# A change to a kernel

A Trainium2 kernel in Tile. Each change is traced through the code before it is run; then its result is given, and at the end why.

## The inputs

From the reference program:

~~~python
D_MODEL = 1024
BATCH = 1
SEQ = 512
DEPTH = 2
N_A_LAYERS = DEPTH // 2
N_B_LAYERS = DEPTH - N_A_LAYERS
A_HEADS = 16
A_HEAD_DIM = D_MODEL // A_HEADS
A_QKV_WIDTH = 3 * A_HEADS * A_HEAD_DIM
Q_BLOCK = 128
B_GROUPS = ((128, 1), (512, 4), (2048, 16))
B_N_GROUPS = len(B_GROUPS)
B_HEADS_PER_GROUP = 8
B_HEAD_DIM = 64
B_WINDOW_STEPS = 128
B_Q_WIDTH = B_N_GROUPS * B_HEADS_PER_GROUP * B_HEAD_DIM
B_OUT_WIDTH = B_HEADS_PER_GROUP * B_HEAD_DIM
B_KV_WIDTH = 2 * B_Q_WIDTH
ALIBI_TOTAL_HEADS = B_N_GROUPS * B_HEADS_PER_GROUP
D_FF = 2816
CONV_WIDTH = 3
RMS_EPS = 1e-6
CHUNK = 64
N_EVEN = (DEPTH + 1) // 2
N_ODD = DEPTH // 2
EPS = 1e-6
ROPE_THETA = 10000.0
GM_GROUPS = 4
GM_GROUP_DIM = 128
GM_WIDTH = GM_GROUPS * GM_GROUP_DIM
GM_BLOCK = 128
MLA_HEADS = 8
MLA_Q_RANK = 384
MLA_KV_RANK = 256
MLA_NOPE = 64
MLA_ROPE = 32
MLA_V = 64
MLA_QK = MLA_NOPE + MLA_ROPE
ATTN_BLOCK = 128
EVEN_IN = 2 * GM_WIDTH + MLA_Q_RANK + MLA_KV_RANK + MLA_ROPE
RET_HEADS = 4
def setup_inputs(seed=0):
    out = dict(first_inputs(seed))
    for name, value in second_inputs(seed + 1).items():
        if name != "x":
            out[name + "_2"] = value
    return out
def setup_inputs(seed=0):
    import zlib
    import numpy as np
    out = dict(_drawn_inputs(seed))
    spreads = {}
    factors = {'mla_q_a_norm_2': 4.993,
     'mla_kv_a_norm_2': 3.434,
     'mla_q_norm_2': 4.904,
     'mla_k_norm_2': 5.011,
     'gm_v_norm_2': 3.221,
     'gm_b_s_2': 2.843,
     'ret_out_norm_2': 3.09}
    for name, (base, spread) in spreads.items():
        noise = np.random.default_rng([zlib.crc32(name.encode()), seed]).standard_normal(out[name].shape)
        drawn = base * np.exp(spread * noise) if base else spread * noise
        out[name] = __import__('jax').numpy.asarray(drawn.astype(out[name].dtype))
    for name, factor in factors.items():
        out[name] = (out[name] * factor).astype(out[name].dtype)
    return out
~~~

## The kernel

This version passes the check below. Parts that the changes do not touch are left out, as marked.

~~~python
import math
from contextlib import ExitStack
import numpy as np
import concourse.bass as bass
import concourse.tile as tile
from concourse import mybir
F32 = mybir.dt.float32
F32R = mybir.dt.float32r
BF16 = mybir.dt.bfloat16
AF = mybir.ActivationFunctionType
ALU = mybir.AluOpType
AX = mybir.AxisListType
P = 128
T = 512
NT = T // P
D = 1024
KD = D // P
EPS = 1e-6
NEG = -1.0e30
DFF = 2816
KF = DFF // P
CHUNK = 1024
B_ORDER = [((0, 1), (0, 2)), ((1, 1), (1, 2)), ((0, 0), (1, 0))]
B_ORDER += [((2, 0), (3, 0)), ((2, 1), (2, 2)), ((3, 1), (3, 2))]
B_FILL = [5.2] * 4 + [7.8] * 4 + [5.2] * 2 + [3.5] * 6 + [2.6] * 8 + [5.2] * 4 + [2.6] * 4
class Plan:
    def __init__(self, nc, pool, raws, splits):
        self.nc, self.pool = nc, pool
        self.raws, self.splits = raws, splits
        self.order, self.at, self.loaded, self.done = [], 0, 0, 0
        self.raw, self.parts = {}, {}
    def add(self, key, ap, kt, cols, gain=None, k0=0):
        kc = max(1, CHUNK // cols)
        for k0 in range(k0, kt, kc):
            k1 = min(kt, k0 + kc)
            self.order.append(((key, k0), ap[:, k0 * cols : k1 * cols], k1 - k0, cols, gain))
    def _load(self, i):
        _, ap, kc, cols, _ = self.order[i]
        t = self.pool.tile([P, CHUNK], F32, tag="raw", name=f"raw{i}", bufs=self.raws)
        self.nc.sync.dma_start(out=t[:, : kc * cols], in_=ap)
        self.raw[i] = t
    def _split(self, i):
        (_, k0), _, kc, cols, gain = self.order[i]
        n = kc * cols
        raw = self.raw.pop(i)
        hi = self.pool.tile([P, CHUNK], F32R, tag="whi", name=f"whi{i}", bufs=self.splits)
        lo = self.pool.tile([P, CHUNK], F32R, tag="wlo", name=f"wlo{i}", bufs=self.splits)
        if gain is None:
            self.nc.scalar.copy(hi[:, :n], raw[:, :n])
            self.nc.vector.tensor_sub(lo[:, :n], raw[:, :n], hi[:, :n].bitcast(F32))
        else:
            for k in range(kc):
                c = slice(k * cols, (k + 1) * cols)
# ... lines 54 to 60 left out
    def load(self, i):
        while self.loaded < min(len(self.order), i + 1, self.done + self.raws):
            self._load(self.loaded)
            self.loaded += 1
    def ahead(self, i, splits=None):
        n = len(self.order)
        while self.done < min(n, i + (splits or self.splits)):
            self.load(self.done + self.raws)
            self._split(self.done)
            self.done += 1
        self.load(self.done + self.raws)
    def take(self, key, k0):
        i = self.at
        assert self.order[i][0] == (key, k0), (self.order[i][0], (key, k0))
        self.ahead(i)
        self.at += 1
        hi, lo, kc, cols = self.parts.pop(i)
        return [
            (hi[:, k * cols : (k + 1) * cols], lo[:, k * cols : (k + 1) * cols]) for k in range(kc)
        ]
class Kernel:
    def __init__(self, ctx, tc, a, out, stop=None):
        self.ctx, self.tc, self.nc, self.a, self.out = ctx, tc, tc.nc, a, out
        self.stop = stop
    def ps(self, tag, name):
        return self.psum.tile([P, T], F32, tag=tag, name=name, bufs=4)
    def mm3(self, out, w, x, start, stop):
        mm = self.nc.tensor.matmul
        mm(out, w[0], x[0], start=start, stop=False)
        mm(out, w[0], x[1], start=False, stop=False)
        mm(out, w[1], x[0], start=False, stop=stop)
    def split(self, hi, lo, src):
        self.nc.scalar.copy(hi, src)
        self.nc.vector.tensor_sub(lo, src, hi.bitcast(F32))
    def vec(self, name, k=0, n=1):
        if name == "fg":
            return self.fg[:, k : k + n]
        at, _ = VEC[name]
        return self.vecs[:, at + k : at + k + n]
    def proj(self, key, kt, cols, rhs, evac, hooks=None, widths=None):
        widths = widths or [P] * (cols // P)
        pss = [self.ps("pj", f"pj_{key}_{i}") for i in range(len(widths))]
        yield from self.rows(key, pss, widths, 0, kt, kt, cols, rhs, evac, hooks)
    @staticmethod
    def take_out(evac, pss, i):
        if i < len(pss) - 1:
            next(evac, None)
        else:
            for _ in evac:
                pass
# ... lines 111 to 128 left out
    def proj_tok(self, key, kt, cols, lhs, evac, hooks=None, toks=None, tag="pj"):
        pss = [self.ps(tag, f"pt_{key}_{i}") for i in range(NT)]
        toks = toks or [slice(t * P, (t + 1) * P) for t in range(NT)]
        kc = max(1, CHUNK // cols)
        out = evac(pss)
# ... lines 134 to 140 left out
                    mm = self.nc.tensor.matmul
                    o = pss[t][:, :cols]
                    mm(o, x[0], w[0], start=(k == 0), stop=False)
                    mm(o, x[0], w[1], start=False, stop=False)
                    mm(o, x[1], w[0], start=False, stop=(k == kt - 1))
                    if k == kt - 1:
                        self.take_out(out, pss, t)
                    yield 0.65 * cols / T
            if hooks and k0 in hooks:
                hooks[k0]()
    def run(self, gen, every=4):
        for n, _ in enumerate(gen):
            if n % every == every - 1:
                self.idle()
    def flush(self):
        while self.pending:
            self.idle()
    @staticmethod
    def drive(main, fill):
        gate, ended = None, False
        def step():
            nonlocal gate, ended
            gate = None
            try:
                v = next(fill)
            except StopIteration:
                ended = True
                return 0.0
            if callable(v):
                gate, v = v, 0.0
            return v
        got = 0.0
        for need in main:
            if callable(need):
                while not need():
                    assert not ended and (gate is None or gate())
                    got += step()
                continue
            got -= need
            while not ended and got < 0 and (gate is None or gate()):
                got += step()
            if ended or got < 0:
                got = 0.0
        while not ended:
            assert gate is None or gate()
            step()
    @staticmethod
    def chain(*gens):
        for g in gens:
            yield from g
    def idle(self):
        if self.pending:
            try:
                next(self.pending[0])
            except StopIteration:
                self.pending.pop(0)
    def new_norm(self, two=False):
        self.acc = self.xp.tile([P, T], F32, tag="acc", name=self.nm("acc"))
        if two:
            self.acc2 = self.xp.tile([P, T], F32, tag="rsb", name=self.nm("acc2"))
        self.xh = self.xp.tile([P, KD, T], F32R, tag="xh", name=self.nm("xh"))
        self.xl = self.xp.tile([P, KD, T], F32R, tag="xl", name=self.nm("xl"))
    def nm(self, s):
        self.n += 1
        return f"{s}_{self.n}"
    def x_ready(self, j, gain):
        if gain == "end":
            self.nc.gpsimd.dma_start(out=self.out[j * P : (j + 1) * P, :], in_=self.x[:, j, :])
            return
        self.x_parts(j, gain)
        self.x_squares(j, gain)
    def x_parts(self, j, gain):
        xj, hi, lo = self.x[:, j, :], self.xh[:, j, :], self.xl[:, j, :]
        if gain is None:
            self.split(hi, lo, xj)
            return
        g = self.vec(gain, j)
        self.nc.scalar.activation(hi, xj, AF.Copy, scale=g)
        self.nc.vector.scalar_tensor_tensor(
            out=lo, in0=xj, scalar=g, in1=hi.bitcast(F32), op0=ALU.mult, op1=ALU.subtract
        )
    def x_squares(self, j, gain):
# ... lines 223 to 225 left out
        if gain == "fg":
            sums.append((self.acc2, self.vec("fin", j)))
        for acc, scale in sums:
            if j == 0:
                nc.scalar.activation(acc, xj, AF.Square, scale=scale)
            else:
                sq = self.xp.tile([P, T], F32, tag="sq", name=self.nm("sq"))
                nc.scalar.activation(sq, xj, AF.Square, scale=scale)
                nc.vector.tensor_add(acc, acc, sq)
    def sum_cols(self, acc, name):
        ps = self.ps("ax", name)
        for t in range(NT):
            self.nc.tensor.matmul(
                ps[:, t : t + 1], acc[:, t * P : (t + 1) * P], self.ones[:, 0:1],
                start=True, stop=True,
            )
        return ps[:, :NT]
    def rsqrt(self, out, src, scale, shape):
        ms = self.sp.tile(list(shape), F32, tag="ms", name=self.nm("ms"))
        self.nc.vector.tensor_scalar(ms, src, scale, EPS, op0=ALU.mult, op1=ALU.add)
        n = math.prod(shape[1:])
        self.nc.gpsimd.tensor_tensor(out, ms, self.mhalf[:, :n], op=ALU.pow)
    def norm_cols(self):
        self.rsc = self.sp.tile([P, NT], F32, tag="rsc", name=self.nm("rsc"))
        self.rsqrt(self.rsc, self.sum_cols(self.acc, self.nm("ssc")), 1.0 / D, (P, NT))
    def spread(self, cols, out):
        ps = self.ps("ax", self.nm("spread"))
        for t in range(NT):
            self.nc.tensor.matmul(
                ps[:, t * P : (t + 1) * P], cols[:, t : t + 1].to_broadcast([P, P]), self.ident,
                start=True, stop=True,
            )
        self.nc.scalar.copy(out, ps)
    def norm_rows(self):
        self.rsb = self.xp.tile([P, T], F32, tag="rsb", name=self.nm("rsb"))
        self.spread(self.rsc, self.rsb)
    def add_to_x(self, j, ps):
        self.nc.vector.tensor_add(self.x[:, j, :], self.x[:, j, :], ps)
    def build(self):
        nc, tc, ctx, a = self.nc, self.tc, self.ctx, self.a
        self.n, self.pending = 0, []
        pool = lambda name, **k: ctx.enter_context(tc.tile_pool(name=name, bufs=1, **k))
        self.cp, self.xp = pool("const"), pool("xp")
        self.sp = ctx.enter_context(tc.tile_pool(name="small", bufs=3))
        wp = pool("w")
        self.psum = pool("psum", space=bass.MemoryType.PSUM)
        self.plan = Plan(nc, wp, 3, 3)
        cp = self.cp
        self.x = self.xp.tile([P, KD, T], F32, name="x")
        self.vecs = cp.tile([P, a["vecs"].shape[1]], F32, name="vecs")
        nc.sync.dma_start(out=self.vecs, in_=a["vecs"])
        self.ident = cp.tile([P, P], F32, name="ident")
        nc.gpsimd.dma_start(out=self.ident, in_=a["ident"])
        self.identb = cp.tile([P, P], BF16, name="identb")
        nc.vector.tensor_copy(self.identb, self.ident)
        self.ones = cp.tile([P, 1], F32, name="ones")
        nc.vector.memset(self.ones, 1.0)
        self.mhalf = cp.tile([P, 64], F32, name="mhalf")
        nc.vector.memset(self.mhalf, -0.5)
        self.fg = cp.tile([P, KD], F32, name="fg")
        nc.vector.tensor_mul(self.fg, self.vec("fin", 0, KD), self.vec("nm0", 0, KD))
        add = self.plan.add
        add("a_v0", a["a_v"][0], KD, 512)
# ... lines 289 to 293 left out
        self.plan_ffn("up0", "dn0")
        kv, mix = lambda k: self.vec("kv", k), lambda k: self.vec("mix1", k)
        add_v = lambda g: add(f"b_v{g}", a["b_v"][g], KD, 512, kv)
        def add_qk(pairs):
            name = "".join(f"{p}{g}" for p, g in pairs)
            for n, gain in (("q", mix), ("k", kv)):
                add(f"b_{n}{name}", a[f"b_{n}"][B_ORDER.index(pairs)], KD, 256, gain)
# ... lines 301 to 321 left out
        for h in range(4):
            if h > 1:
                self.plan_odd_out(h - 2)
            for n in "qk":
                add(f"o_{n}{h}", a[f"o_{n}"][h], KD, 256)
            add(f"o_v{h}", a["o_v"][h], KD, 512)
# ... lines 328 to 365 left out
    def finish(self):
        for j in range(KD):
            self.nc.sync.dma_start(out=self.out[j * P : (j + 1) * P, :], in_=self.x[:, j, :])
    def plan_out(self, name, kt, late):
        ap = self.a[name]
        for g in range(2):
            self.plan.add(f"{name}{g}", ap[g], kt - late, 256)
        for g in range(2):
            self.plan.add(f"{name}{g}", ap[g], kt, 256, k0=kt - late)
        for g in range(2, 4):
            self.plan.add(f"{name}{g}", ap[g], kt, 256)
    def out_proj(self, name, kt, late, o, gain):
        def evac(g):
            def f(pss):
                for i, ps in enumerate(pss):
                    self.add_to_x(2 * g + i, ps)
                    self.x_ready(2 * g + i, gain)
                    yield
            return f
        pss = {g: [self.ps("pj", f"{name}_{g}_{i}") for i in range(2)] for g in range(2)}
        def part(g, k0, k1):
            yield from self.rows(
                f"{name}{g}", pss[g], [P, P], k0, k1, kt, 256, lambda k, f: o(k), evac(g)
            )
        def first():
            for g in range(2):
                yield from part(g, 0, kt - late)
        def rest():
            for g in range(2):
                yield from part(g, kt - late, kt)
            for g in range(2, 4):
                yield from self.proj(f"{name}{g}", kt, 256, lambda k, f: o(k), evac(g))
        return first(), rest()
    def xrhs(self, k, f=0):
        return self.xh[:, k, :], self.xl[:, k, :]
    def attend(self, pool, name, pairs, score, value, out, step, ready, early=None, rows=None):
        nc = self.nc
        PT, Ps = {}, {}
        def scores(p, qi):
            n = (qi + 1) * P
            scs = [self.ps("ax", f"asc{name}{p}_{qi}_{h}") for h in range(2)]
            for h in range(2):
                score(p, h, qi, scs[h])
            m = self.sp.tile([P, 2], F32, tag="am", name=self.nm("am"))
            l = self.sp.tile([P, 2], F32, tag="al", name=self.nm("al"))
            scale = rows(p, qi) if rows else None
            for h in range(2):
                pt = pool.tile([P, T], F32, tag=f"ap{h}", name=f"ap{name}{p}_{qi}_{h}", bufs=2)
                c = slice(h, h + 1)
                nc.vector.tensor_reduce(m[:, c], scs[h][:, :n], axis=AX.X, op=ALU.max, negate=True)
                if rows:
                    nc.vector.tensor_mul(m[:, c], m[:, c], scale[:, c])
                nc.scalar.activation(
                    pt[:, :n], scs[h][:, :n], AF.Exp, bias=m[:, c], accum_out=l[:, c],
                    scale=scale[:, c] if rows else 1.0,
                )
                Ps[p, qi, h] = pt
            r = self.sp.tile([P, 2], F32, tag="ar", name=self.nm("ar"))
# ... lines 424 to 427 left out
        def turn(p, qi):
            if qi == 0:
                PT[p] = pool.tile([P, 20, P], F32, tag="apt", name=f"apt_{name}{p}")
# ... lines 431 to 433 left out
                tp = self.ps("ax", f"atp{name}{p}_{qi}_{h}")
# ... lines 435 to 448 left out
        def values(p):
            pv = self.ps("ax", f"apv{name}{p}")
            pt = PT.pop(p)
            for kj in range(NT):
                for h in range(2):
                    b = 16 - 4 * kj if h else 5 * kj
                    nc.tensor.matmul(
                        pv[64 * h : 64 * h + 64, kj * P :], value(p, h, kj),
                        pt[:, b : b + NT - kj, :].rearrange("p b q -> p (b q)"),
                        start=(kj == 0), stop=(kj == NT - 1),
                    )
            self.split(*out(p), pv)
# ... lines 461 to 480 left out
    def phase_a(self):
        nc, tc = self.nc, self.tc
        with ExitStack() as ctx:
            pool = ctx.enter_context(tc.tile_pool(name="pa", bufs=1))
            V = pool.tile([P, NT, D], F32, name="aV")
            oh = pool.tile([P, KD, T], F32R, name="aoh")
            ol = pool.tile([P, KD, T], F32R, name="aol")
            sel = pool.tile([P, 16], F32, name="asel")
            nc.gpsimd.dma_start(out=sel, in_=self.a["sel"])
            tri0 = pool.tile([P, P], F32, name="atri0")
            nc.gpsimd.dma_start(out=tri0, in_=self.a["tri"])
            tri = pool.tile([P, P], BF16, name="atri")
            nc.vector.tensor_copy(tri, tri0)
            ck = pool.tile([P, T], F32R, name="ack")
            nc.vector.memset(ck.bitcast(F32), 0.0)
            def evac_v(g):
                def f(pss):
                    for t in range(NT):
                        nc.scalar.activation(
                            V[:, t, g * T : (g + 1) * T], pss[t], AF.Copy, scale=self.rsc[:, t : t + 1]
                        )
                        yield
                return f
            def evac_f(pss):
                yield
                ps = pss[0][:16, :]
                t = lambda n: pool.tile([16, T], F32, tag=f"f{n}", name=f"f{n}")
# ... lines 508 to 525 left out
            KB = [pool.tile([P, T], F32R, name=f"akb{i}") for i in range(4)]
# ... lines 527 to 529 left out
            def proj_qk(p):
                def evac(pss):
                    t = [pool.tile([P, T], F32, tag=f"f{i}", name=f"aqk{p}_{i}") for i in range(2)]
# ... lines 533 to 538 left out
                    tiles = lambda h, names: [
                        pool.tile([P, T], F32R, tag=f"a{n}{h}", name=f"a{n}{p}_{h}", bufs=2)
                        for n in names
                    ]
                    def queries(h):
                        r, s = slice(64 * h, 64 * h + 64), 2 * p + h
                        qa, qb = qk[p, h] = tiles(h, ("qa", "qb"))
                        nc.gpsimd.tensor_copy(qb[high, :], sel[high, s : s + 1].to_broadcast([64, T]))
                        nc.scalar.copy(qa[low, :], t[0][r, :])
                        nc.vector.tensor_sub(qb[low, :], t[0][r, :], qa[low, :].bitcast(F32))
                        yield
                        nc.scalar.copy(qa[high, :], t[0][r, :])
                        yield
                    def keys(h):
                        r = slice(64 * h, 64 * h + 64)
                        (ka,), kb = tiles(h, ("ka",)), KB[2 * (p % 2) + h]
                        nc.scalar.copy(ka[low, :], t[1][r, :])
                        nc.vector.tensor_sub(ka[high, :], t[1][r, :], ka[low, :].bitcast(F32))
                        yield
                        nc.scalar.copy(kb[low, :], t[1][r, :])
                        qk[p, h] += ka, kb
                    started.add(p)
                    self.pending.append(self.chain(*(f(h) for h in range(2) for f in (queries, keys))))
                return self.proj(f"a_qk{p}", KD, 256, self.xrhs, evac)
            def score(p, h, qi, ps):
                qa, qb, ka, kb = qk[p, h]
                n = (qi + 1) * P
                q = slice(qi * P, n)
                nc.tensor.matmul(ps[:, :n], qa[:, q], ka[:, :n], start=True, stop=False)
                nc.tensor.matmul(ps[:, :n], qb[:, q], kb[:, :n], start=False, stop=False)
                nc.tensor.matmul(ps[:, q], self.identb, tri, start=False, stop=True)
            started, done = set(), set()
            self.run(proj_qk(0))
            self.run(self.pending.pop())
            def ready(p):
                if p not in started:
                    return False
                while (p, 1) not in qk or len(qk[p, 1]) < 4:
                    self.idle()
                return True
            def out(p):
                done.add(p)
                return oh[:, p, :], ol[:, p, :]
            begin, rest = self.out_proj("a_o", KD, 1, lambda k: (oh[:, k, :], ol[:, k, :]), "ffn0")
            def late():
                yield lambda: 6 in done
                yield from begin
# ... lines 586 to 595 left out
    def plan_ffn(self, up, dn):
        for i in range(KF):
            self.plan.add(f"{up}_{i}", self.a[up][i], KD, 256)
        self.plan_out(dn, KF, 2)
    def ffn(self, up, dn, conv, gain):
        nc, tc = self.nc, self.tc
        with ExitStack() as ctx:
            pool = ctx.enter_context(tc.tile_pool(name=f"p_{up}", bufs=1))
            mh = pool.tile([P, KF, T], F32R, name=f"mh_{up}")
            ml = pool.tile([P, KF, T], F32R, name=f"ml_{up}")
            first = {}
            def filtered(c, ps, ft):
                u = pool.tile([P, T], F32, tag="u", name=self.nm(f"u{conv}"), bufs=2)
                w = [self.vec(f"cw{conv}", tap * 2 * KF + ft) for tap in range(3)]
                nc.vector.tensor_mul(u, ps, self.rsb)
                nc.scalar.activation(c, u, AF.Identity, scale=w[2], bias=self.vec(f"cb{conv}", ft))
                for s in (1, 2):
                    nc.vector.scalar_tensor_tensor(
                        out=c[:, s:], in0=u[:, : T - s], scalar=w[2 - s], in1=c[:, s:],
                        op0=ALU.mult, op1=ALU.add,
                    )
            def evac(i):
                half, k = i % 2, i - i % 2
                gate = (half == 1) == (conv is not None)
                def f(pss):
                    c = pool.tile([P, 2, T], F32, tag=f"c{half}", name=f"c_{up}_{i}")
# ... lines 622 to 648 left out
    def phase_b(self):
        nc, tc = self.nc, self.tc
        NB = 3
        with ExitStack() as ctx:
            pool = ctx.enter_context(tc.tile_pool(name="pb", bufs=1))
            tile_ = lambda shape, dt, tag, name=None, bufs=1: pool.tile(
                list(shape), dt, tag=tag, name=name or tag, bufs=bufs
            )
            V = tile_((P, NB, NT, T), F32, "bV")
# ... lines 658 to 664 left out
            def norm_cols():
                ps = self.ps("ax", "b_ssc")
                for o in range(2):
                    for t in range(NT):
                        sl = every4[t] if o else slice(t * P, (t + 1) * P)
                        c = o * NT + t
                        nc.tensor.matmul(
                            ps[:, c : c + 1], self.acc[:, sl], self.ones[:, 0:1], start=True, stop=True
                        )
                self.rsc = self.sp.tile([P, 2 * NT], F32, tag="rsc8", name="b_rsc")
                self.rsqrt(self.rsc, ps[:, : 2 * NT], 1.0 / D, (P, 2 * NT))
            def evac_v(g):
                def f(pss):
                    for t in range(NT):
                        c = t + (NT if g else 0)
                        nc.scalar.activation(V[:, g, t, :], pss[t], AF.Copy, scale=self.rsc[:, c : c + 1])
                        yield
                return f
            qk, have = {}, set()
            def proj_v(g, hooks=None):
                toks = every4 if g else None
                yield from self.proj_tok(f"b_v{g}", KD, 512, self.xrhs, evac_v(g), hooks, toks)
                have.add(g)
# ... lines 688 to 716 left out
            def scores(u):
                p, g, h, blocks = units[u]
                Q, K = qk["q", p, g], qk["k", p, g]
                r = slice(64 * h, 64 * h + 64)
                ps = self.ps("ax", f"bs{u}")
# ... lines 722 to 761 left out
            def turn(u):
                p, g, h, blocks = units[u]
                s = live.pop(u)
                n = P * sum(len(ks) for _, ks in blocks)
                tp = self.ps("ax", f"bt{u}")
                for b in range(n // P):
                    nc.tensor.transpose(tp[:, b * P : (b + 1) * P], s[:, b * P : (b + 1) * P], self.ident)
                pt = tile_((P, T), F32, "bpt", f"bpt{u}", bufs=2)
                nc.scalar.copy(pt[:, :n], tp[:, :n])
                live[u] = pt
# ... lines 772 to 775 left out
                    pvs[p, g] = self.ps("ax", f"bpv{p}_{g}")
# ... lines 777 to 799 left out
                    ps = self.ps("ax", f"bma{p}_{g}")
# ... lines 801 to 808 left out
                ps = self.ps("ax", f"bmb{p}")
# ... lines 810 to 835 left out
                ps = self.ps("ax", f"bmc{p}")
# ... lines 837 to 845 left out
                    ps = self.ps("ax", f"bmd{p}_{g}")
# ... lines 847 to 858 left out
            def attend():
                n = len(units)
                for u in range(n + 2):
                    step = B_FILL[min(u, n - 1)] / 3
                    if u < n:
                        nxt = units[min(u + 1, n - 1)][:2]
                        yield lambda: ("k", *nxt) in qk
                        scores(u)
                    self.idle()
                    yield step
                    if 0 < u <= n:
                        turn(u - 1)
                    self.idle()
                    yield step
                    if u > 1:
                        p, g = units[u - 2][:2]
                        yield lambda: g in have
                        values(u - 2)
                        if last[p] == u - 2:
                            self.pending.append(merge(p))
                    yield step
                while self.pending:
                    self.idle()
                    yield step
            def late():
                yield lambda: 2 in merged
                yield from begin
# ... lines 886 to 888 left out
            qks = [proj_qk(pairs) for pairs in B_ORDER[1:]]
            fill = self.chain(*qks[:2], proj_v(0), *qks[2:], late())
            self.drive(attend(), fill)
            self.new_norm()
            self.run(rest)
    def phase_even(self):
        nc, tc = self.nc, self.tc
        H, QK, R = 8, 96, 32
        with ExitStack() as ctx:
            pool = ctx.enter_context(tc.tile_pool(name="pe", bufs=1))
            tile_ = lambda shape, dt, tag, name=None, bufs=1: pool.tile(
                list(shape), dt, tag=tag, name=name or tag, bufs=bufs
            )
            def load(name, shape, tag=None, bufs=1):
                t = tile_(shape, F32, tag or f"e_{name}", f"e_{name}", bufs)
                nc.gpsimd.dma_start(out=t, in_=self.a[f"e_{name}"])
                return t
# ... lines 906 to 912 left out
            nc.vector.memset(maskb[:64, 64:], NEG)
            qcol = tile_((P, 1), F32, "e_qcol")
            nc.vector.tensor_scalar(qcol, self.vec("qn"), QK**-0.5, None, op0=ALU.mult)
            rs1b = tile_((P, T), F32, "ap1", "e_rs1b", 2)
            def norm_cols():
                s1 = self.sum_cols(self.acc, "e_ss1")
                s2 = self.sum_cols(self.acc2, "e_ss2")
                t = lambda n: tile_((P, NT), F32, n)
                self.rs1, q, rs2, self.rsc = t("e_rs1"), t("e_q"), t("e_rs2"), t("e_rsc")
                self.rsqrt(self.rs1, s1, 1.0 / D, (P, NT))
                nc.vector.tensor_mul(q, self.rs1, self.rs1)
                nc.vector.tensor_mul(q, q, s2)
                self.rsqrt(rs2, q, 1.0 / D, (P, NT))
                nc.vector.tensor_mul(self.rsc, self.rs1, rs2)
# ... lines 927 to 930 left out
            def evac_c(g):
                def f(pss):
                    for i, ps in enumerate(pss):
# ... lines 934 to 940 left out
                        c = tile_((P, T), F32, "e_t", f"e_cf{n}", bufs=3)
                        nc.vector.tensor_mul(c, ps, self.rsb)
                        acc = accs[n >= 3]
                        if n in (0, 3):
                            nc.scalar.square(acc, c)
                        else:
                            sq = tile_((P, T), F32, "e_t", f"e_sq{n}", bufs=3)
                            nc.scalar.square(sq, c)
                            nc.vector.tensor_add(acc, acc, sq)
                        gain = self.vec("qa", n) if n < 3 else self.vec("kva", n - 3)
                        hi = c_all[:, 0, n, :]
                        nc.scalar.activation(hi, c, AF.Copy, scale=gain)
# ... lines 953 to 958 left out
            def norm_rows():
                self.norm_rows()
                self.spread(self.rs1, rs1b)
                def normed():
                    for j in range(KD):
                        xj = self.x[:, j, :]
                        nc.vector.scalar_tensor_tensor(
                            out=xj, in0=xj, scalar=self.vec("fin", j), in1=rs1b,
                            op0=ALU.mult, op1=ALU.mult,
                        )
                        yield
                self.pending.append(normed())
            keep = []
            held = lambda pss: keep.extend(pss) or iter(())
            self.run(self.proj("e_c0", KD, 256, self.xrhs, held, {4: norm_cols}))
            first = {0: lambda: (norm_rows(), self.run(evac_c(0)(keep)))}
            self.run(self.proj("e_c1", KD, 256, self.xrhs, evac_c(1), first))
            tabs = [
                self.xp.tile([P, NT, 4, 16], F32, tag="acc", name="e_tabq"),
# ... lines 978 to 989 left out
            def latent_cols():
                for i, n in enumerate((384, 256)):
                    self.rsqrt(rl[i], self.sum_cols(accs[i], f"e_ssl{i}"), 1.0 / n, (P, NT))
                ps = self.ps("ax", "e_kpe")
                for t in range(NT):
                    nc.tensor.transpose(
                        ps[:, t * R : (t + 1) * R], kT["pe"][:, t * P : (t + 1) * P], self.ident[:R, :R]
                    )
                nc.scalar.copy(kpe, ps[:, : NT * R].rearrange("p (t r) -> p t r", r=R))
# ... lines 999 to 1003 left out
            def evac_v(pss):
                for t, ps in enumerate(pss):
                    nc.scalar.activation(
                        v[:, t], ps.rearrange("p (g c) -> p g c", c=P), AF.Gelu_apprx_tanh,
                        scale=self.rsc[:, t : t + 1],
                    )
                    yield
            def v_sums():
                for t in range(NT):
                    sq = tile_((P, 4, P), F32, "e_t", f"e_sv{t}", bufs=3)
                    nc.vector.tensor_mul(sq, v[:, t], v[:, t])
                    nc.vector.tensor_reduce(sv[:, t], sq, axis=AX.X, op=ALU.add)
                    yield
                self.rsqrt(rv, sv, 1.0 / P, (P, NT, 4))
            def v_scaled():
                for t in range(NT):
                    nc.vector.tensor_mul(v[:, t], v[:, t], rv[:, t, :, None].to_broadcast([P, 4, P]))
                    yield
            def gating():
                for g in range(4):
                    ps = self.ps("pj", f"e_g{g}")
                    for n in range(NT):
                        nc.tensor.matmul(
                            ps[:, n * P : (n + 1) * P], v[:, n, g, :], ws[:, g, :], start=True, stop=True
                        )
                    nc.vector.scalar_tensor_tensor(
                        out=s[:, g], in0=ps.rearrange("p (n t) -> p n t", t=P), scalar=self.vec("gmv", g),
                        in1=bias[:, g : g + 1, :].to_broadcast([P, NT, P]), op0=ALU.mult, op1=ALU.add,
                    )
                    yield 0.9
            def evac_u(g):
                def f(pss):
                    for i, ps in enumerate(pss):
                        n = 2 * g + i
                        c = tile_((P, T), F32, "e_t", f"e_u{n}", bufs=3)
                        nc.vector.tensor_mul(c, ps, self.rsb)
                        self.pending.append(gated_u(n, c))
                        yield
                return f
            def gated_u(n, c):
                t = tile_((P, T), F32, "e_t", f"e_ut{n}", bufs=3)
                nc.scalar.square(t, c)
                yield
                nc.vector.tensor_scalar(t, t, 0.044715, 1.0, op0=ALU.mult, op1=ALU.add)
                nc.vector.tensor_mul(t, t, c)
                nc.scalar.activation(t, t, AF.Tanh, scale=math.sqrt(2.0 / math.pi))
                yield
                yield
                nc.vector.scalar_tensor_tensor(
                    out=c, in0=t, scalar=1.0, in1=c, op0=ALU.add, op1=ALU.mult
                )
                nc.vector.scalar_tensor_tensor(
                    out=c, in0=c, scalar=0.5, in1=s[:, n].rearrange("p n t -> p (n t)"),
                    op0=ALU.mult, op1=ALU.mult,
                )
                nc.scalar.copy(ah[:, 0, n, :], c)
                yield
                yield
                nc.vector.tensor_sub(ah[:, 1, n, :], c, ah[:, 0, n, :].bitcast(F32))
            q = tile_((P, NT, H, QK), F32, "e_qt")
            k = tile_((P, NT, H, QK), F32, "e_kt")
            V = tile_((P, NT, T), F32, "e_V")
            lat = lambda at: lambda n: (c_all[:, 0, at + n, :], c_all[:, 1, at + n, :])
            def rotate(out1, out2, x1, x2, tab, shape, name):
# ... lines 1068 to 1072 left out
                    tile_((P, T), F32, "e_t", f"e_rot{name}{i}", bufs=3)[:, :n].rearrange(pat, **kw)
# ... lines 1074 to 1081 left out
                nc.vector.tensor_add(out2, t[1], t[0])
            def squares(i, src, t, g, w):
                sq = tile_((P, 4, QK), F32, "e_t", f"e_sqt{i}{t}{g}", bufs=3)
                nc.scalar.square(sq[:, :, :w], src)
                nc.vector.tensor_reduce(ss[:, i, t, 4 * g : 4 * g + 4], sq[:, :, :w], axis=AX.X, op=ALU.add)
            ready = set()
            four = [slice(0, 4), slice(4, 8)]
            def query_sums(g):
                hs = four[g]
                for t in range(NT):
                    squares(0, q[:, t, hs], t, g, QK)
                    yield
                self.rsqrt(rh[:, 0, :, hs], ss[:, 0, :, hs], 1.0 / QK, (P, NT, 4))
            def queries(g):
                hs = four[g]
                tab = lambda n: tabs[0][:, :, None, n, :].to_broadcast([P, NT, 4, 16])
                x1, x2 = q[:, :, hs, 64:80], q[:, :, hs, 80:96]
                rotate(x1, x2, x1, x2, tab, (NT, 4, 16), f"q{g}")
                yield
            def shared():
                sq = tile_((P, NT, R), F32, "e_t", "e_sqp", bufs=3)
                nc.scalar.square(sq, kpe)
                nc.vector.tensor_reduce(sp, sq, axis=AX.X, op=ALU.add)
                x1, x2 = kpe[:, :, :16], kpe[:, :, 16:]
                rotate(x1, x2, x1, x2, lambda n: tabs[1][:, :, n, :], (NT, 16), "k")
                yield
            def key_sums(g):
                hs = four[g]
                for t in range(NT):
                    squares(1, k[:, t, hs, :64], t, g, 64)
                    if t % 2:
                        yield
                nc.vector.tensor_add(
                    ss[:, 1, :, hs], ss[:, 1, :, hs], sp[:, :, None].to_broadcast([P, NT, 4])
                )
                self.rsqrt(rh[:, 1, :, hs], ss[:, 1, :, hs], 1.0 / QK, (P, NT, 4))
            def keys(g):
                hs = four[g]
                r = rh[:, 1, :, hs, None]
                for t in range(0, NT, 2):
                    two = slice(t, t + 2)
                    nc.vector.tensor_mul(
                        k[:, two, hs, :64], k[:, two, hs, :64], r[:, two].to_broadcast([P, 2, 4, 64])
                    )
                    yield
                for t in range(NT):
                    nc.vector.tensor_mul(
                        k[:, t, hs, 64:], kpe[:, t, None, :].to_broadcast([P, 4, R]),
                        r[:, t].to_broadcast([P, 4, R]),
                    )
                    if t % 2:
                        yield
                ready.add(g)
            sp = tile_((P, NT), F32, "e_sp")
            def evac_q(g):
                def f(pss):
                    for t, ps in enumerate(pss):
                        nc.scalar.activation(
                            q[:, t, four[g], :], ps[:, :384].rearrange("p (h d) -> p h d", d=QK),
                            AF.Copy, scale=rl[0][:, t : t + 1],
                        )
                        if t < NT - 1:
                            yield
                return f
            def evac_k(pss):
                for t, ps in enumerate(pss):
                    nc.scalar.activation(
                        k[:, t, :, :64], ps.rearrange("p (h d) -> p h d", d=64),
                        AF.Copy, scale=rl[1][:, t : t + 1],
                    )
                    yield
            def evac_V(pss):
                for t, ps in enumerate(pss):
                    nc.scalar.activation(V[:, t, :], ps, AF.Copy, scale=rl[1][:, t : t + 1])
                    yield
            def tok(key, kt, cols, at, evac, tag):
                self.run(self.proj_tok(key, kt, cols, lat(at), evac, tag=tag), 2)
            self.run(self.proj_tok("e_v", KD, 512, self.xrhs, evac_v, {2: latent_cols}))
            self.flush()
            self.pending += [shared(), v_sums()]
            tok("e_uq0", 3, 384, 0, evac_q(0), "ax")
            self.pending.append(query_sums(0))
            tok("e_ukv0", 2, 512, 3, evac_k, "pj")
            self.pending += [key_sums(0), v_scaled(), queries(0), keys(0)]
            tok("e_ukv1", 2, 512, 3, evac_V, "ax")
            tok("e_uq1", 3, 384, 0, evac_q(1), "pj")
            while any(g.__name__ == "v_scaled" for g in self.pending):
                self.idle()
            self.run(gating(), 1)
            self.flush()
            self.pending += [key_sums(1), query_sums(1), queries(1), keys(1)]
            bh = tile_((P, 2, 5, T), F32R, "e_c", "e_b")
            heads = {}
            def turned(p, h):
                for n, src, col in (("q", q, qcol), ("k", k, self.vec("kn"))):
                    ps = self.ps("ax", f"e_{n}p{p}{h}")
                    for t in range(NT):
                        nc.tensor.transpose(
                            ps[:QK, t * P : (t + 1) * P], src[:, t, 2 * p + h, :], self.ident
                        )
                    o = tile_((QK, T), F32, f"e_{n}T", f"e_{n}T{p}{h}", 3)
                    nc.scalar.activation(o, ps[:QK, :], AF.Copy, scale=col[:QK])
                    heads[p, h, n] = o
            done = set()
            def score(p, h, qi, ps):
                n = (qi + 1) * P
                nc.tensor.matmul(
                    ps[:, :n], heads[p, h, "q"][:, qi * P : n], heads[p, h, "k"][:, :n],
                    start=True, stop=False,
                )
                nc.tensor.matmul(ps[:, qi * P : n], self.identb, maskb, start=False, stop=True)
            def early(p, qi):
                if qi > 1 and p < 3:
                    while (p + 1) // 2 not in ready:
                        self.idle()
                    turned(p + 1, qi - 2)
            def out(p):
                done.add(p)
                return bh[:, 0, p, :], bh[:, 1, p, :]
            value = lambda p, h, kj: V[:, kj, (2 * p + h) * 64 : (2 * p + h + 1) * 64]
            def o(n):
                t, i = (ah, n) if n < 4 else (bh, n - 4)
                return t[:, 0, i, :], t[:, 1, i, :]
            for h in range(2):
                turned(0, h)
            begin, rest = self.out_proj("e_o", KD, 1, o, "nf0")
            def gated():
                yield lambda: 2 in done
                self.flush()
                yield from begin
            us = [self.proj(f"e_u{g}", KD, 256, self.xrhs, evac_u(g)) for g in range(2)]
            fill = self.chain(*us, gated())
            main = self.attend(
                pool, "e", 4, score, value, out, 1.3, lambda p: True, early,
                lambda p, qi: rh[:, 0, qi, 2 * p : 2 * p + 2],
            )
            self.drive(main, fill)
            self.new_norm()
            self.run(rest)
    def plan_odd_out(self, h):
        for g in range(4):
            self.plan.add(f"o_o{h}{g}", self.a["o_o"][4 * h + g], 4, 256)
    def phase_odd(self):
        nc, tc = self.nc, self.tc
        H = 4
        with ExitStack() as ctx:
            pool = ctx.enter_context(tc.tile_pool(name="po", bufs=1))
            tile_ = lambda shape, dt, tag, name=None, bufs=1: pool.tile(
                list(shape), dt, tag=tag, name=name or tag, bufs=bufs
            )
            trig = tile_((P, 2, T), F32, "o_trig")
            nc.gpsimd.dma_start(out=trig, in_=self.a["o_trig"])
            parts, decay = {}, {}
            def proj(h):
# ... lines 1236 to 1255 left out
                def evac_v(pss):
                    o = tile_((P, 2, NT, T), F32R, "o_v", f"o_v{h}")
                    for t, ps in enumerate(pss):
                        c = tile_((P, T), F32, "o_t", f"o_vt{h}{t}", 4)
                        nc.scalar.activation(c, ps, AF.Copy, scale=self.rsc[:, t : t + 1])
                        self.split(o[:, 0, t, :], o[:, 1, t, :], c)
                        if t < NT - 1:
                            yield
                    parts["v", h] = o
                def evac_g(g):
                    def f(pss):
                        if g == 0:
                            parts["g", h] = tile_((P, 4, T), F32, "o_g", f"o_g{h}")
                        o = parts["g", h]
                        for i, ps in enumerate(pss):
                            nc.vector.tensor_mul(o[:, 2 * g + i, :], ps, self.rsb)
                            if i == 0:
                                yield
                        og = o[:, 2 * g : 2 * g + 2, :]
                        nc.scalar.activation(og, og, AF.Silu)
                    return f
                key = lambda n: f"o_{n}{h}"
                if h == 0:
                    keep = []
                    def rows():
                        self.norm_rows()
                        for i in range(2):
                            nc.vector.tensor_mul(trig[:, i, :], trig[:, i, :], self.rsb)
                        self.run(evac_rot("q")(keep))
                    yield from self.proj(
                        key("q"), KD, 256, self.xrhs, lambda pss: keep.extend(pss) or iter(()),
                        {4: self.norm_cols},
                    )
                    yield from self.proj(key("k"), KD, 256, self.xrhs, evac_rot("k"), {0: rows})
                else:
                    for n in "qk":
                        yield from self.proj(key(n), KD, 256, self.xrhs, evac_rot(n))
                yield from self.proj_tok(key("v"), KD, 512, self.xrhs, evac_v)
# ... lines 1294 to 1296 left out
            def retain(h):
                q, k, v = (parts.pop((n, h)) for n in "qkv")
                d = decay.pop(h)
                wh = tile_((P, 10, P), F32R, "o_wh", f"o_wh{h}")
                wl = tile_((P, 10, P), F32R, "o_wl", f"o_wl{h}")
                spans = []
                at = 0
                for j in range(NT):
                    n = T - j * P
                    ps = self.ps("ax", f"o_s{h}{j}")[:, :n]
# ... lines 1307 to 1312 left out
                    self.split(w[0], w[1], t)
                    spans.append((j, w))
                    at += NT - j
                    yield 1.5
# ... lines 1317 to 1319 left out
                for e in range(4):
                    ps = self.ps("ax", f"o_pv{h}{e}")
# ... lines 1322 to 1325 left out
                    if e == 0:
                        nc.scalar.square(acc, ps)
                    else:
                        sq = tile_((P, T), F32, "o_t", f"o_sq{h}{e}", 4)
                        nc.scalar.square(sq, ps)
# ... lines 1331 to 1333 left out
                rc = self.sp.tile([P, NT], F32, tag="rsc", name=f"o_rc{h}")
# ... lines 1335 to 1337 left out
                self.spread(rc, rb)
                g = parts.pop(("g", h))
                oh = tile_((P, 2, 4, T), F32R, "o_o", f"o_o{h}")
                for e in range(4):
                    ge = g[:, e, :]
                    nc.vector.tensor_mul(ge, ge, rb)
                    nc.vector.scalar_tensor_tensor(
                        out=ge, in0=o[:, e, :], scalar=self.vec("ret", 4 * h + e), in1=ge,
                        op0=ALU.mult, op1=ALU.mult,
                    )
# ... lines 1348 to 1350 left out
            def out_proj(h):
                o = outs.pop(h)
                def evac(g):
                    def f(pss):
                        for i, ps in enumerate(pss):
                            j = 2 * g + i
                            self.add_to_x(j, ps)
                            if h == H - 1:
                                self.x_ready(j, "nf1")
                            yield
                    return f
                for g in range(4):
                    yield from self.proj(
                        f"o_o{h}{g}", 4, 256, lambda k, f: (o[:, 0, k, :], o[:, 1, k, :]), evac(g)
                    )
            self.run(proj(0))
            self.drive(retain(0), proj(1))
            for h in range(1, H):
                self.drive(
                    retain(h), self.chain(out_proj(h - 1), *([proj(h + 1)] if h + 1 < H else []))
                )
            self.new_norm()
            self.run(out_proj(H - 1))
VEC = {}
def _vec_layout():
    at = 0
    for name, n in (
        ("mix0", 8), ("ffn0", 8), ("mix1", 8), ("kv", 8), ("ffn1", 8), ("fin", 8),
        ("nm0", 8), ("nf0", 8), ("nm1", 8), ("nf1", 8),
        ("cw0", 132), ("cb0", 44), ("cw1", 132), ("cb1", 44), ("bf", 1),
        ("qa", 3), ("kva", 2), ("gmv", 4), ("qn", 1), ("kn", 1), ("ret", 16),
    ):
        VEC[name] = (at, n)
        at += n
    return at
NVEC = _vec_layout()
def _cols(v):
    v = np.asarray(v)
    return v.reshape(-1, P).T
def _pack(w, groups):
    kt = w.shape[0] // P
    out = []
    for ranges in groups:
        g = np.concatenate([w[:, lo:hi] for lo, hi in ranges], axis=1)
        out.append(g.reshape(kt, P, -1).transpose(1, 0, 2).reshape(P, -1))
    return np.ascontiguousarray(np.stack(out))
def _even(n, c, at=0):
    return [[(at + i * c, at + (i + 1) * c)] for i in range(n)]
def _trig(half):
    f = np.float32
    inv = f(10000.0) ** (-np.arange(half, dtype=f) / f(half))
    ang = np.arange(T, dtype=f)[:, None] * inv[None, :]
    return np.cos(ang).astype(f), np.sin(ang).astype(f)
def layouts(i):
# ... lines 1405 to 1418 left out
    BQ = 3 * 512
# ... lines 1420 to 1434 left out
    for n, (at, g, c) in {"q": (0, 4, 256), "k": (1024, 4, 256), "v": (2048, 4, 512), "g": (4096, 8, 256)}.items():
# ... lines 1436 to 1501 left out
def make(arrays, stop=None):
    import concourse.bacc as bacc
    nc = bacc.Bacc("TRN2", target_bir_lowering=False, num_devices=1)
    aps = {
        n: nc.dram_tensor(f"in_{n}", v.shape, mybir.dt.from_np(v.dtype), kind="ExternalInput").ap()
        for n, v in arrays.items()
    }
    out = nc.dram_tensor("out_x", (D, T), F32, kind="ExternalOutput").ap()
    with tile.TileContext(nc) as tc, ExitStack() as ctx, tc.manual_schedule():
        Kernel(ctx, tc, aps, out, stop).build()
    return nc
def kernel(**inputs):
    from concourse.bass_utils import run_bass_kernel_spmd
    arrays = layouts({n: np.asarray(v) for n, v in inputs.items()})
    nc = make(arrays)
    r = run_bass_kernel_spmd(nc, [{f"in_{n}": v for n, v in arrays.items()}], core_ids=[0])
    return np.ascontiguousarray(r.results[0]["out_x"].T)[None]
~~~

## The check

Each version is built for the chip and then run in the instruction-level simulator with its race detector on. The run must end, and the outputs must be finite and agree with the reference within bounds. A version can fail by a data race, a semaphore race, a deadlock, NaN or inf, wrong values, a read of memory that it has not written, or a refusal by the build. The simulator fills memory that was never written with NaN and refuses most reads of bytes that still belong to an earlier tile. Tile gives a tile its slot at its first write; tiles of one tag take their slots in the order in which the code first writes them, while other ready work may be reordered; a deadlock over slots is found when the kernel is built. The race detector takes semaphore waits and drains, with what follows from them, as order. Queue order serves between TensorE's matmuls and transposes, except in the row-tile case below; on another engine it does not order a compute instruction's write after an earlier compute instruction's read, whatever the distance. It also counts as data races, when nothing orders them, two engines on one PSUM bank and 32-partition quadrant, reads included; two matmuls from different row tiles of one tiling mode into one bank and quadrant; and two Pool instructions in which different Q7 cores both read or both write the same 16 partitions, the cores being counted from each operand's start partition. A wait on an engine's compute instruction covers its earlier compute instructions. Most reads of SBUF or PSUM bytes last written under another tensor's name are refused, padding included.

## Change 1, to the kernel above

~~~diff
--- before.py
+++ after.py
@@ -1168,12 +1168,11 @@
             while any(g.__name__ == "v_scaled" for g in self.pending):
                 self.idle()
             self.run(gating(), 1)
-            self.flush()
-            self.pending += [key_sums(1), query_sums(1), queries(1), keys(1)]
             bh = tile_((P, 2, 5, T), F32R, "e_c", "e_b")
             heads = {}
-            def turned(p, h):
-                for n, src, col in (("q", q, qcol), ("k", k, self.vec("kn"))):
+            def turned(p, h, names="qk"):
+                for n in names:
+                    src, col = (q, qcol) if n == "q" else (k, self.vec("kn"))
                     ps = self.ps("ax", f"e_{n}p{p}{h}")
                     for t in range(NT):
                         nc.tensor.transpose(
@@ -1202,9 +1201,20 @@
             def o(n):
                 t, i = (ah, n) if n < 4 else (bh, n - 4)
                 return t[:, 0, i, :], t[:, 1, i, :]
-            for h in range(2):
-                turned(0, h)
             begin, rest = self.out_proj("e_o", KD, 1, o, "nf0")
+            def start():
+                while any(g.__name__ == "queries" for g in self.pending):
+                    self.idle()
+                    yield 1.3
+                for h in range(2):
+                    turned(0, h, "q")
+                while 0 not in ready:
+                    self.idle()
+                    yield 1.3
+                for h in range(2):
+                    turned(0, h, "k")
+                self.pending += [key_sums(1), query_sums(1), queries(1), keys(1)]
+                yield 1.3
             def gated():
                 yield lambda: 2 in done
                 self.flush()
@@ -1212,10 +1222,10 @@
             us = [self.proj(f"e_u{g}", KD, 256, self.xrhs, evac_u(g)) for g in range(2)]
             fill = self.chain(*us, gated())
             main = self.attend(
-                pool, "e", 4, score, value, out, 1.3, lambda p: True, early,
+                pool, "e", 4, score, value, out, 1.6, lambda p: True, early,
                 lambda p, qi: rh[:, 0, qi, 2 * p : 2 * p + 2],
             )
-            self.drive(main, fill)
+            self.drive(self.chain(start(), main), fill)
             self.new_norm()
             self.run(rest)
     def plan_odd_out(self, h):
~~~

### Trace

1. The hunks, in order.
 - After `self.run(gating(), 1)` the `self.flush()` and the append of `key_sums(1), query_sums(1), queries(1), keys(1)` go. This touches `self.pending`, tag `e_t` (3 slots), `ss`, `rh`, `q`, `k`.
 - `turned(p, h, names="qk")` can now transpose q alone or k alone. It uses PSUM tag `ax` and tags `e_qT`, `e_kT` (3 slots each).
 - The two `turned(0, h)` calls go. A generator `start()` does q, then k, then the append, with `yield 1.3` between.
 - The `attend` step goes from 1.3 to 1.6.
 - `drive` runs `chain(start(), main)` against `fill`.

2. What is pending when `start()` begins? `run(..., 2)` idles every second yield.
 - `e_uq0` gives 3*4 = 12 yields, so 6 idles: `shared` takes 2, `v_sums` 4.
 - `e_ukv0` gives 8 yields, so 4 idles: `v_sums` 1, `query_sums(0)` 3.
 - `e_ukv1` gives 4 idles: `query_sums(0)` 2, `key_sums(0)` 2.
 - `e_uq1` gives 6 idles: `key_sums(0)` 1, `v_scaled` 5.
 - `gating` gives 4 idles: `queries(0)` 2, `keys(0)` 2.

 `keys(0)` then has 3 idles left: two key blocks, and the end that does `ready.add(g)`. (The loop head of `proj_tok` is partly left out; one yield per (k, t) is taken.)

3. Is q for group 0 final before `turned(0, h, "q")`? `queries(0)` holds the rotation and is already popped, so the `queries` loop makes no trip. `q[:, t, 0..1, :]` was written by `evac_q(0)` and the rotation, both emitted earlier and under that name. It closes.

4. Is k final before `turned(0, h, "k")`? `while 0 not in ready` runs three trips, and the third reaches `ready.add(g)` after `k[:, t, hs, 64:]` for t = 2, 3. Each trip yields 1.3. The transposes follow all writes of heads 0 to 3. It closes.

5. Slots and operands of `turned`. `e_qT` receives q00 and q01, and `e_kT` receives k00 and k01, two of 3 slots each. `early` adds the next pair with heads released as pair 0 ends, in the same per-tag order as before. Each `ax` tile is read by its `activation` right after its four transposes. `col[:QK]` is a [96, 1] slice of `qcol` or `kn`, the same operands as before. It closes.

6. Does the late arrival of group 1 matter for `rh` or for the transposed heads? Pairs 0 and 1 use heads 0 to 3. `early(1, 2)` waits for `(p + 1) // 2 = 1` in `ready` before `turned(2, 0)`. The rows for pairs 2 and 3 come after that. It closes.

7. Next, `e_t`. `evac_u` writes `c` (tag `e_t`, 3 slots) from the fill and only appends `gated_u(n, c)` to the pending list. That generator makes the last reads of `c`. So c0 and c1 hold two slots until everything in front of `gated_u` has been emitted. What stands in front after the append, in idles?
 - `key_sums(1)`: 3.
 - `query_sums(1)`: 5.
 - `queries(1)`: 2, the rotation being on its first, idle 9.
 - `keys(1)`: 5.

 `gated_u(0)` begins at idle 16.

8. How many `e_t` slots does the rotation need? Most of `rotate` is left out, but the printed `tile_((P, T), F32, "e_t", f"e_rot{name}{i}", bufs=3)` makes separate tiles, and `nc.vector.tensor_add(out2, t[1], t[0])` reads two at once. At least two must be live together. With c0 and c1 held there is one free slot. The second rotation tile would wait for c0's release, which needs `gated_u(0)`, emitted later on the same engine. That is a cycle. Idle 9 must therefore come before c1 is written.

9. When is c1 written? `e_u0` is 8 k tiles by 2 widths, 16 groups of three 512-column matmuls. `proj_tok` prices such a group at `0.65 * cols / T` = 0.65. `rows` is left out, so the same price is an assumption. c1 then comes with group 16, at 10.4.
 - Before the change: if each yield of `attend` is a whole step, `drive` pays 1.3 per main yield, two groups each, so c1 falls in the eighth yield of `attend`. Group 1 was already pending at the first.
 - After the change: `start()` yields four times, 5.2 in all, or 8 groups. `key_sums(1)` is appended only before the fourth. If each yield is again a whole step, 1.6, the first `attend` yield reaches 6.8 (11 groups), the second 8.4 (13) and the third 10.0 (16, with overshoot). c1 then falls in the third yield of `attend`.

10. How many idles lie between the append and that third yield? The idles of `attend` are left out. Nine are needed, three per yield. Phase B's own `attend` makes one `self.idle()` before most of its yields, and two per unit. At one per yield the count is 3, in `key_sums(1)`; at two it is 6, in `query_sums(1)`. In both the rotation comes with c0 and c1 held.

11. Does `early` rescue it? Its forced idle loop starts at p = 1, qi = 2, the seventh unit. For p = 0 it tests `0 in ready`, already true. If `attend` yields once per unit, the old fill stood at 6*1.3 = 7.8 there, below 10.4, so the forced loop emitted the rotation before c1. The new fill stands at about 5.2 + 6*1.6 = 14.8, well past 10.4. The old margin disappears in that layout. With two yields per unit the old version needed 9 idles within 8 yields; the new one needs 9 within 3.

12. Second pressure point: c2 and c3 from `e_u1` follow, c3 at 20.8. At a whole step per yield, that was `attend` yield 16 before and is yield 10 now (5.2 + 16 = 21.2). `gated_u(0)` starts its `t` at idle 16 and frees c0 at idle 21; `gated_u(1)` last reads its `t` at idle 25. Both c tiles want slots by then. At two idles per yield only 20 have passed, unless the forced loop adds some. At three, 30 have passed and it fits. The same cycle threatens here.

13. Other places. `gated()` flushes before `begin`, so `ah` is complete. `bh` on tag `e_c` follows the last read of `c_all` in `tok`. The plan order is unchanged, since the `e_u` blocks and then those of `begin` are taken in the fill, as before. `ss` and `rh` slices for group 1 are disjoint from group 0's reads, and Tile orders any overlap. `begin, rest` needs no slot before its first write. These close.

14. Weighing. Data flow for q and k holds. The fault met first, if any, is the slot cycle on `e_t`: 5.2 of fill is spent before or just as the group 1 work is queued, and the larger step brings c1 forward to the third yield. The rotation of `queries(1)` then needs two slots with one free. The escape is three or more idles per `attend` yield, or costlier groups in `rows`, neither of which is visible. The likelier forecast is a deadlock over slots found at the build, with real uncertainty from those lines.

Verdict before the run: it deadlocks (chance of passing: 40 in 100).

### Result

The version deadlocked.

~~~text
DeadlockException: Deadlock detected!
Tile raw236_10889 (needed by I-10890, InstDMACopy from kernel.py::40) is waiting for a slot of tag 'raw' of pool 'w' (bufs=3); all of that tag's slots are held by raw233_10559, raw234_10640, raw235_10712.
Tile e_rotq12_10819 (needed by I-10822, InstTensorTensor from kernel.py::1079) is waiting for a slot of tag 'e_t' of pool 'pe' (bufs=3); all of that tag's slots are held by e_rotq10_10817, e_rotq11_10818, e_u0_10762.
Tile e_kp11_10874 (needed by I-10875, InstMatmult from kernel.py::1178) is waiting for a slot of tag 'ax' of pool 'psum' (bufs=4); all of that tag's slots are held by asce0_3_0_10847, asce0_3_1_10848, atpe0_1_1_10836, e_qp11_10867.
If the tiles on a line above must be live at the same time, raise bufs= for their tag or give some of them another tag.
  line 1526, in kernel: nc = make(arrays)
  line 1520, in make: with tile.TileContext(nc) as tc, ExitStack() as ctx, tc.manual_schedule():
~~~

## Trying a fix

Steps 7 and 8 found this cycle on `e_t`; the count is tighter: `e_rotq12` needs a third slot beside `e_rotq10` and `e_rotq11`, so `e_u0` alone blocks it. `evac_u` must emit older pending work before writing `c`, which also bounds step 12's later tiles.

~~~diff
--- before.py
+++ after.py
@@ -1036,4 +1036,6 @@
                     for i, ps in enumerate(pss):
                         n = 2 * g + i
+                        while len(self.pending) > 1:
+                            self.idle()
                         c = tile_((P, T), F32, "e_t", f"e_u{n}", bufs=3)
                         nc.vector.tensor_mul(c, ps, self.rsb)
~~~

Before `e_u0`, at most `keys(1)` stays pending, and it takes no `e_t` tile, so the rotation gets all three slots. Each later `c` finds at most one `gated_u`: two `c` tiles and one `t` fill three slots. The forced generators allocate no PSUM and need nothing emitted later. The `raw` and `ax` waits are likely consequences of the stalled Vector queue; a separate `ax` cycle behind the new start remains the risk. Chance of passing: 85 in 100.

The patched version passed the check.

The pass confirms that no slot cycle is left on any tag; the patched version was not run on a chip. The patch cures the fault. It gives up some spreading: `query_sums(1)` and `queries(1)` are finished in the fill before `e_u0` is written. "`evac_u` must emit older pending work" is too strong, since serving `gated_u` ahead of that work would also break the cycle. The feared `ax` cycle did not appear.

## Why change 1 failed

Tile keeps the first writes of one tag in code order, and a slot comes free only after the last use of the tile in it. A tile whose last reader is still in `self.pending` therefore takes a slot from all the work queued ahead of that reader. The rotation runs inside one `next`, so no reader of `e_u0` can be emitted between its tiles, and the message shows that three of them are live at once.

Nothing in `evac_u` enforced this before the change. Likely the protection was only distance: group 1 was queued before `drive` began, and the fill had no head start from `start()`.

On a chip. The build stops while the instructions are being ordered, so no program exists and nothing reaches a chip.

The trace in hindsight. The forecast was right. Step 7 and the cycle in step 8 decided it: the last reads of an `e_u` tile wait behind `queries(1)`, whose rotation then lacks an `e_t` slot.

Step 8 "Idle 9 must therefore come before c1 is written" sets the limit too late: `rotate` needs three tiles at once, so idle 9 must come before c0 is written. Step 10 "the rotation comes with c0 and c1 held" is false, since `e_u1` is not among the holders, and step 14 "needs two slots with one free" is false too: it needed three with two free.

Steps 9 to 11 rested on an assumed `rows` price and the unseen yields of `attend`; the result settles that the group 1 rotation met a held `e_u0`. Step 12's second squeeze was not reached in the failing build. In the patched version each `c` is written with at most one generator pending, so the squeeze cannot arise.

To carry over. When a change reorders the generators of a shared first-in-first-out work list, or changes when they are queued or how fast they are served, count for each tag the tiles already written whose last reader sits behind other work, plus all the tiles that work needs live at once, against `bufs`.
